# A change to a kernel

A Trainium2 kernel in Tile for eight cores. Each change is traced through the code before it is run; then its result is given, and at the end why.

## The inputs

From the reference program:

~~~python
D_MODEL = 1024
BATCH = 1
SEQ = 1024
DEPTH = 1
D_MIX = D_MODEL
HEAD_DIM = 128
GM_HEADS = 4
GM_WIDTH = GM_HEADS * HEAD_DIM
GM_CHUNK = 128
DN_HEADS = 4
DN_DK = 128
DN_DV = 128
DN_KEY = DN_HEADS * DN_DK
DN_VAL = DN_HEADS * DN_DV
DN_CHUNK = 64
CONV_W = 4
D_IN = 2 * GM_WIDTH + 2 * DN_KEY + 2 * DN_VAL + 2 * DN_HEADS
N_EXPERTS = 32
TOP_K = 4
D_FF = D_MODEL
SWIGLU_LIMIT = 7.0
SWIGLU_ALPHA = 1.702
MOE_BLOCK = 128
EPS = 1e-6
kernel_name = "hymba_gmlp_gdn_moe_layer"
_drawn_inputs = setup_float32
def setup_float32(seed: int = 0) -> dict:
    key = jax.random.key(0)
    ks = jax.random.split(key, 20)
    f32 = jnp.float32
    nrm = lambda k, shape, scale: jax.random.normal(k, shape, f32) * scale
    gain = lambda k, shape: 1.0 + 0.02 * jax.random.normal(k, shape, f32)
    dt = jnp.exp(jax.random.uniform(ks[8], (DEPTH, DN_HEADS), f32, np.log(1e-3), np.log(1e-1)))
    return {
        "x": nrm(ks[0], (BATCH, SEQ, D_MODEL), 1.0),
        "norm_mix_g": gain(ks[1], (DEPTH, D_MODEL)),
        "w_in": nrm(ks[2], (DEPTH, D_MODEL, D_IN), D_MODEL ** -0.5),
        "gm_norm_g": gain(ks[3], (DEPTH, GM_HEADS, HEAD_DIM)),
        "gm_ws": nrm(ks[4], (DEPTH, GM_HEADS, GM_CHUNK, GM_CHUNK), GM_CHUNK ** -0.5),
        "gm_bs": gain(ks[5], (DEPTH, GM_HEADS, GM_CHUNK)),
        "dn_conv_w": nrm(ks[6], (DEPTH, CONV_W, 3 * DN_KEY), CONV_W ** -0.5),
        "dn_a_log": jnp.log(jax.random.uniform(ks[7], (DEPTH, DN_HEADS), f32, 1.0, 16.0)),
        "dn_dt_bias": dt + jnp.log(-jnp.expm1(-dt)),
        "dn_norm_g": gain(ks[9], (DEPTH, DN_DV)),
        "w_out": nrm(ks[10], (DEPTH, D_MIX, D_MODEL), D_MIX ** -0.5),
        "norm_ffn_g": gain(ks[11], (DEPTH, D_MODEL)),
        "router_w": nrm(ks[12], (DEPTH, D_MODEL, N_EXPERTS), D_MODEL ** -0.5),
        "router_b": nrm(ks[13], (DEPTH, N_EXPERTS), 0.01),
        "exp_w_gu": nrm(ks[14], (DEPTH, N_EXPERTS, D_MODEL, 2 * D_FF), D_MODEL ** -0.5),
        "exp_b_gu": nrm(ks[15], (DEPTH, N_EXPERTS, 2 * D_FF), 0.01),
        "exp_w_down": nrm(ks[16], (DEPTH, N_EXPERTS, D_FF, D_MODEL), D_FF ** -0.5),
        "exp_b_down": nrm(ks[17], (DEPTH, N_EXPERTS, D_MODEL), 0.01),
        "final_norm_g": gain(ks[18], (D_MODEL,)),
    }
def setup_float32(seed=0):
    import zlib
    import numpy as np
    out = dict(_drawn_inputs(seed))
    spreads = {}
    factors = {'gm_norm_g': 2.924, 'exp_b_gu': 8.0, 'exp_b_down': 8.0, 'final_norm_g': 2.9}
    for name, (base, spread) in spreads.items():
        noise = np.random.default_rng([zlib.crc32(name.encode()), seed]).standard_normal(out[name].shape)
        drawn = base * np.exp(spread * noise) if base else spread * noise
        out[name] = __import__('jax').numpy.asarray(drawn.astype(out[name].dtype))
    for name, factor in factors.items():
        out[name] = (out[name] * factor).astype(out[name].dtype)
    return out
def setup_inputs():
    return {k: jnp.asarray(v).astype(jnp.bfloat16) for k, v in setup_float32(0).items()}
~~~

## The kernel

This version passes the check below.

~~~python
import concourse.bass as bass
from concourse import mybir
F32 = mybir.dt.float32
BF = mybir.dt.bfloat16
U32 = mybir.dt.uint32
I32 = mybir.dt.int32
AF = mybir.ActivationFunctionType
OP = mybir.AluOpType
PSUM = bass.MemoryType.PSUM
GROUPS = [list(range(8))]
EPS = 1e-6
W = 256
NJ = W // 128
NEARLY = 5
NLATER = 3
TRASH = 1024
def input_shard_spec():
    ax = ("core_a", "core_b", "hbm")
    return {
        "exp_w_gu": (None, ax, None, None),
        "exp_b_gu": (None, ax, None),
        "exp_w_down": (None, ax, None, None),
    }
def kernel(tc, ins, outs):
    nc = tc.nc
    out = outs[0]
    V, A, G, T, S = nc.vector, nc.scalar, nc.gpsimd, nc.tensor, nc.sync
    pid = nc.partition_id()
    head = pid // 2
    half = pid % 2
    chunk = half * 4 + head
    hn_all = nc.dram_tensor("hn_all", [1024, 1024], BF)
    partial = [nc.dram_tensor(f"partial{n}", [1024 + 128, 512], BF) for n in range(2)]
    const_cm = tc.tile_pool(name="const", bufs=1)
    const = const_cm.__enter__()
    wpool_cm = tc.tile_pool(name="wexp", bufs=5)
    wpool = wpool_cm.__enter__()
    ps_cm = tc.tile_pool(name="ps", bufs=8, space=PSUM)
    psp = ps_cm.__enter__()
    def ps(shape, dt=F32):
        return psp.tile(shape, dt, name="psb", tag="psb")
    def cst(shape, dt, name):
        return const.tile(shape, dt, name=name, tag=name)
    tables = {"switch": None, "used": []}
    def nosync(first, then):
        tc.add_manual_dep(then.ins, first.ins.name,
                          mybir.DependencyInfo(mybir.DependencyClass.NoSync, mybir.DependencyReason.DATA),
                          reason="activation table")
    def table(name):
        sw = A.preload_act_table_set(name)
        for u in tables["used"]:
            nosync(u, sw)
        if tables["switch"] is not None:
            nosync(tables["switch"], sw)
        tables["switch"], tables["used"] = sw, []
    def act_fn(*args, **kw):
        r_ = A.activation(*args, **kw)
        nosync(tables["switch"], r_)
        tables["used"].append(r_)
        return r_
    def rsqrt(out_, in_, scale):
        p = out_.shape[0]
        act_fn(out_, in_, AF.Ln, bias=epsc[0:p, :], scale=scale)
        act_fn(out_, out_, AF.Exp, scale=-0.5)
    x = ins["x"]
    w3 = ins["w_in"][0].rearrange("(k p) c -> p k c", p=128)
    S1 = tc.tile_pool(name="s1", bufs=1)
    cur = [S1.__enter__()]
    def sb(shape, dt, name, tag=None):
        return cur[0].tile(shape, dt, name=name, tag=tag or name)
    wout = sb([128, 8, 1024], BF, "wout")
    act = sb([128, 3, 512], BF, "act")
    zg = sb([128, 4, 128], F32, "zg")
    mixT = sb([128, 8, 128], BF, "mixT")
    tri = sb([128, 128], F32, "tri")
    gtx = sb([128, 128], F32, "gtx")
    lvl = sb([128, 7, 128], BF, "lvl")
    ones_f = sb([128, 128], F32, "ones_f")
    flag = sb([128, 2], F32, "flag")
    vecs = sb([128, 32], F32, "vecs")
    alog = sb([128, 4], BF, "alog")
    dtb = sb([128, 4], BF, "dtb")
    ab = sb([128, 4, 2], F32, "ab")
    beta = sb([128, 4], F32, "beta")
    rwf = sb([128, 8, 32], F32, "rwf")
    SE = tc.tile_pool(name="se", bufs=1, side="right")
    cur[0] = SE.__enter__()
    xt = sb([128, 4, 1024], BF, "xt")
    for c in range(4):
        S.dma_start(xt[:, c, :], x[0, bass.ds(half * 512 + c * 128, 128), :])
    rows = sb([32, 128], BF, "rows")
    A.dma_start(rows[0:8, :], ins["norm_mix_g"][0].rearrange("(k p) -> k p", p=128))
    xh = sb([4, 1024], BF, "xh")
    V.memset(xh[:], 0.0)
    A.dma_start(xh[0:3, :], x[0, 509:512, :])
    A.dma_start(rows[8:12, :], ins["gm_bs"][0])
    cwsrc = ins["dn_conv_w"][0]
    for i in range(3):
        A.dma_start(rows[12 + 4 * i:16 + 4 * i, :], cwsrc[:, bass.ds(head * 128 + 512 * i, 128)])
    A.dma_start(rows[24:32, :], ins["norm_ffn_g"][0].rearrange("(k p) -> k p", p=128))
    wqkv = sb([128, 8, 3, 128], BF, "wqkv")
    for i in (1, 0, 2):
        S.dma_start(wqkv[:, :, i, :], w3[:, :, bass.ds(head * 128 + 1024 + 512 * i, 128)])
    wz = sb([128, 8, 130], BF, "wz")
    S.dma_start(wz[:, :, 0:128], w3[:, :, bass.ds(head * 128 + 2560, 128)])
    wab = sb([128, 8, 8], BF, "wab")
    S.dma_start(wab[:], w3[:, :, 3072:3080])
    G.dma_start(alog[:], ins["dn_a_log"][0:1, :].to_broadcast([128, 4]))
    G.dma_start(dtb[:], ins["dn_dt_bias"][0:1, :].to_broadcast([128, 4]))
    dng = sb([128, 128], BF, "dng")
    G.dma_start(dng[:], ins["dn_norm_g"][0:1, :].to_broadcast([128, 128]))
    wgm = sb([128, 8, 1024], BF, "wgm")
    for k in range(0, 8, 4):
        S.dma_start(wgm[:, k:k + 4, :], w3[:, k:k + 4, 0:1024])
    ws = sb([128, 4, 128], BF, "ws")
    S.dma_start(ws[:], ins["gm_ws"][0].rearrange("h t s -> t h s"))
    gmg = sb([128, 512], BF, "gmg")
    S.dma_start(gmg[:], ins["gm_norm_g"].rearrange("o h c -> o (h c)").to_broadcast([128, 512]))
    wo3 = ins["w_out"][0].rearrange("(k p) c -> p k c", p=128)
    for k in range(0, 8, 4):
        S.dma_start(wout[:, k:k + 4, :], wo3[:, k:k + 4, :])
    xo = cst([128, 1024], BF, "xo")
    S.dma_start(xo[:], x[0, bass.ds(chunk * 128, 128), :])
    rw = cst([128, 8, 32], BF, "rw")
    S.dma_start(rw[:], ins["router_w"][0].rearrange("(k p) e -> p k e", p=128))
    rb = cst([128, 32], BF, "rb")
    S.dma_start(rb[:], ins["router_b"][0:1, :].to_broadcast([128, 32]))
    fg = cst([128, 1024], BF, "fg")
    S.dma_start(fg[:], ins["norm_ffn_g"][0:1, :].to_broadcast([128, 1024]))
    bds = cst([32, 1024], BF, "bds")
    S.dma_start(bds[:], ins["exp_b_down"][0])
    bgu_r = cst([64, 128], BF, "bgu_r")
    S.dma_start(bgu_r[:], ins["exp_b_gu"][0].rearrange("e (m p) -> (e m) p", p=128))
    fing = cst([128, 1024], BF, "fing")
    S.dma_start(fing[:], ins["final_norm_g"].rearrange("(o d) -> o d", o=1).to_broadcast([128, 1024]))
    wexp = [[None] * 3 for _ in range(4)]
    def expert_part(n):
        e, i = n // 3, n % 3
        if i < 2:
            return ins["exp_w_gu"][0, e].rearrange("(k p) c -> p k c", p=128)[:, :, i * 1024:(i + 1) * 1024]
        return ins["exp_w_down"][0, e].rearrange("(k p) c -> p k c", p=128)
    def load_expert_part(n, pool, after=None):
        wtile = pool.tile([128, 8, 1024], BF, name="wexp", tag="wexp")
        if after is not None:
            G.tensor_copy(wtile[:, 0:8:4, 0:1], after)
        for k in range(0, 8, 4):
            S.dma_start(wtile[:, k:k + 4, :], expert_part(n)[:, k:k + 4, :])
        wexp[n // 3][n % 3] = wtile
    for n in range(NEARLY):
        load_expert_part(n, wpool)
    epsc = cst([128, 1], F32, "epsc")
    V.memset(epsc[:], EPS)
    table("natural_log_exp_and_others")
    ones_bf = cst([128, 128], BF, "ones_bf")
    V.memset(ones_bf[:], 1.0)
    id_bf = cst([128, 128], BF, "id_bf")
    G.affine_select(out=id_bf[:], in_=ones_bf[:], pattern=[[-1, 128]], compare_op=OP.is_equal,
                    fill=0.0, base=0, channel_multiplier=1)
    id_f = cst([128, 128], F32, "id_f")
    G.tensor_copy(id_f[:], id_bf[:])
    fl_i = sb([128, 8], F32, "fl_i")
    G.iota(fl_i[:], pattern=[[1, 8]], base=0, channel_multiplier=0, allow_small_or_imprecise_dtypes=True)
    V.tensor_copy(flag[:, 0:1], fl_i[:, bass.ds(half, 1)])
    V.memset(ones_f[:], 1.0)
    G.affine_select(out=tri[:], in_=ones_f[:], pattern=[[1, 128]], compare_op=OP.is_ge, fill=0.0,
                    base=0, channel_multiplier=-1)
    G.affine_select(out=gtx[:], in_=ones_f[:], pattern=[[-1, 128]], compare_op=OP.is_ge, fill=0.0,
                    base=-1, channel_multiplier=1)
    vecs_ps = ps([128, 32], BF)
    T.transpose(vecs_ps[:], rows[:], id_bf[0:32, 0:32])
    V.tensor_copy(vecs[:], vecs_ps[:])
    gmix, bs, cw, gffn = vecs[:, 0:8], vecs[:, 8:12], vecs[:, 12:24], vecs[:, 24:32]
    dg = sb([128, 3, 4, 128], BF, "dg")
    ss = sb([128, 8], F32, "ss")
    sq = sb([128, 2, 1024], BF, "sq")
    rr = sb([128, 4], F32, "rr")
    ssh = sb([4, 1], F32, "ssh")
    rrh = sb([4, 1], F32, "rrh")
    xT = sb([128, 8, 516], BF, "xT")
    for c in range(4):
        if c % 2:
            V.scalar_tensor_tensor(sq[:, 1, :], xt[:, c, :], 1.0, xt[:, c, :], OP.mult, OP.mult, accum_out=ss[:, c:c + 1])
        else:
            A.activation(sq[:, 0, :], xt[:, c, :], AF.Square, accum_out=ss[:, c:c + 1])
        rsqrt(rr[:, c:c + 1], ss[:, c:c + 1], 1.0 / 1024)
        V.tensor_scalar(xt[:, c, :], xt[:, c, :], rr[:, c:c + 1], None, OP.mult)
    A.activation(sq[0:4, 0, :], xh[:], AF.Square, accum_out=ssh[:])
    rsqrt(rrh[:], ssh[:], 1.0 / 1024)
    V.tensor_scalar(xh[:], xh[:], rrh[:], flag[0:4, 0:1], OP.mult, OP.mult)
    for k in range(8):
        pt = ps([128, 4, 128], BF)
        for c in range(4):
            T.transpose(pt[:, c, :], xt[:, c, k * 128:(k + 1) * 128], id_bf[:])
        if k % 2:
            A.activation(xT[:, k, 3:515], pt[:].rearrange("p c t -> p (c t)"), AF.Copy, scale=gmix[:, k:k + 1])
        else:
            V.tensor_scalar(xT[:, k, 3:515], pt[:].rearrange("p c t -> p (c t)"), gmix[:, k:k + 1], None, OP.mult)
    pth = ps([128, 8, 4], BF)
    for k in range(8):
        T.transpose(pth[:, k, :], xh[:, k * 128:(k + 1) * 128], id_bf[0:4, 0:4])
    V.tensor_tensor(xT[:, :, 0:3], pth[:, :, 0:3], gmix[:].unsqueeze(2).to_broadcast([128, 8, 3]), OP.mult)
    for i in (1, 0, 2):
        for j in range(4):
            G.tensor_scalar(dg[:, i, j, :], id_bf[:], cw[:, 4 * i + j:4 * i + j + 1], 0.5, OP.mult, OP.mult)
    V.memset(lvl[:], -1.0)
    for li in range(7):
        s_ = 1 << li
        nb = 64 // s_
        v_ = lvl[:, li, :].rearrange("p (b f) -> p b f", f=2 * s_)
        G.affine_select(out=v_, in_=v_, pattern=[[-2 * s_, nb], [0, 2 * s_]], compare_op=OP.is_ge, fill=0.0,
                        base=-s_, channel_multiplier=1)
        G.affine_select(out=v_, in_=v_, pattern=[[2 * s_, nb], [0, 2 * s_]], compare_op=OP.is_ge, fill=0.0,
                        base=2 * s_ - 1, channel_multiplier=-1)
        G.affine_select(out=v_, in_=v_, pattern=[[0, nb], [-1, 2 * s_]], compare_op=OP.is_ge, fill=0.0,
                        base=s_ - 1, channel_multiplier=0)
    pre = sb([128, 3, 516], BF, "pre")
    th = sb([128, 3, 512], BF, "th")
    G.tensor_copy(wz[:, :, 128:129], wab[:, :, bass.ds(head, 1)])
    G.tensor_copy(wz[:, :, 129:130], wab[:, :, bass.ds(head + 4, 1)])
    table("gelu_and_others")
    def project(i):
        pa = ps([128, 260])
        pb = ps([128, 256])
        for k in range(8):
            T.matmul(pa[:, 0:259], lhsT=wqkv[:, k, i, :], rhs=xT[:, k, 0:259], start=(k == 0), stop=(k == 7))
            T.matmul(pb[:], lhsT=wqkv[:, k, i, :], rhs=xT[:, k, 259:515], start=(k == 0), stop=(k == 7))
        A.activation(pre[:, i, 0:259], pa[:, 0:259], AF.Copy)
        V.tensor_copy(pre[:, i, 259:515], pb[:])
    def convolve(i):
        pc = ps([128, 512])
        for j in range(4):
            T.matmul(pc[:], lhsT=dg[:, i, j, :], rhs=pre[:, i, j:j + 512], start=(j == 0), stop=(j == 3))
        act_fn(th[:, i, :], pc[:], AF.Tanh)
        V.scalar_tensor_tensor(act[:, i, :], th[:, i, :], 1.0, pc[:], OP.add, OP.mult)
    zs = sb([128, 4, 128], F32, "zs")
    zt = sb([128, 4, 128], F32, "zt")
    def project_z(c):
        pz = ps([128, 130])
        for k in range(8):
            T.matmul(pz[:], lhsT=xT[:, k, 3 + c * 128:131 + c * 128], rhs=wz[:, k, :], start=(k == 0), stop=(k == 7))
        act_fn(zt[:, c, :], pz[:, 0:128], AF.Tanh, scale=0.5)
        V.scalar_tensor_tensor(zs[:, c, :], zt[:, c, :], 1.0, pz[:, 0:128], OP.add, OP.mult)
        V.tensor_copy(ab[:, c, :], pz[:, 128:130])
    project(1)
    project(0)
    convolve(1)
    project_z(0)
    project_z(1)
    convolve(0)
    project_z(2)
    project_z(3)
    act_fn(beta[:], ab[:, :, 1], AF.Tanh, scale=0.5)
    V.tensor_scalar(beta[:], beta[:], 0.5, 0.5, OP.mult, OP.add)
    project(2)
    convolve(2)
    qT, kT, vT = act[:, 0, :], act[:, 1, :], act[:, 2, :]
    dngh = sb([128, 128], F32, "dngh")
    G.tensor_scalar(dngh[:], dng[:], 0.5, None, OP.mult)
    G.tensor_tensor(zg[:], zs[:], dngh[:].unsqueeze(1).to_broadcast([128, 4, 128]), OP.mult)
    xTo = sb([128, 8, 128], BF, "xTo")
    G.tensor_copy(xTo[:], xT[:, :, bass.ds(head * 128 + 3, 128)])
    gu_ = sb([128, 512], BF, "gu_")
    gv_ = sb([128, 512], BF, "gv_")
    pv = ps([128, 512])
    pu = ps([128, 512])
    for k in range(8):
        T.matmul(pv[:], lhsT=xTo[:, k, :], rhs=wgm[:, k, 512:1024], start=(k == 0), stop=(k == 7))
    act_fn(gv_[:], pv[:], AF.Gelu)
    for k in range(8):
        T.matmul(pu[:], lhsT=xTo[:, k, :], rhs=wgm[:, k, 0:512], start=(k == 0), stop=(k == 7))
    act_fn(gu_[:], pu[:], AF.Gelu)
    gss = sb([128, 4], F32, "gss")
    gsq = sb([128, 512], BF, "gsq")
    G.tensor_tensor(gsq[:], gv_[:], gv_[:], OP.mult)
    V.tensor_reduce(out=gss[:], in_=gsq[:].rearrange("p (h c) -> p h c", c=128), op=OP.add, axis=mybir.AxisListType.X)
    table("natural_log_exp_and_others")
    rsqrt(gss[:], gss[:], 1.0 / 128)
    vn = sb([128, 512], BF, "vn")
    for h in range(4):
        hs = slice(h * 128, (h + 1) * 128)
        V.scalar_tensor_tensor(vn[:, hs], gv_[:, hs], gss[:, h:h + 1], gmg[:, hs], OP.mult, OP.mult)
    pw = ps([128, 4, 128], BF)
    for h in range(4):
        T.transpose(pw[:, h, :], ws[:, h, :], id_bf[:])
    wsT = sb([128, 4, 128], BF, "wsT")
    V.tensor_tensor(wsT[:], pw[:], tri[:].unsqueeze(1).to_broadcast([128, 4, 128]), OP.mult)
    def gmlp_tail():
        pg = ps([128, 4, 128])
        for h in range(4):
            T.matmul(pg[:, h, :], lhsT=wsT[:, h, :], rhs=vn[:, h * 128:(h + 1) * 128], start=True, stop=True)
        mixa = sb([128, 4, 128], BF, "mixa")
        for h in range(4):
            V.scalar_tensor_tensor(mixa[:, h, :], pg[:, h, :], bs[:, h:h + 1], gu_[:, h * 128:(h + 1) * 128], OP.add, OP.mult)
        pm = ps([128, 4, 128], BF)
        for h in range(4):
            T.transpose(pm[:, h, :], mixa[:, h, :], id_bf[:])
        A.activation(mixT[:, 0:4, :], pm[:], AF.Copy)
    gmlp_tail()
    G.tensor_tensor(rwf[:], rw[:], gffn[:].unsqueeze(2).to_broadcast([128, 8, 32]), OP.mult)
    bgu_ps = ps([128, 64], BF)
    T.transpose(bgu_ps[:], bgu_r[:], id_bf[0:64, 0:64])
    bgu = cst([128, 64], F32, "bgu")
    V.tensor_copy(bgu[:], bgu_ps[:])
    bup = bgu[:].rearrange("p (e i m) -> p e i m", e=4, i=2)[:, :, 1, :]
    V.tensor_scalar(bup, bup, 1.0, None, OP.add)
    SE.__exit__(None, None, None)
    wpool2_cm = tc.tile_pool(name="wexp2", bufs=NLATER, reuse_waits="tile", side="right")
    wpool2 = wpool2_cm.__enter__()
    SG = tc.tile_pool(name="sg", bufs=1, reuse_waits="tile", side="right")
    cur[0] = SG.__enter__()
    for n in range(NEARLY, NEARLY + NLATER - 1):
        load_expert_part(n, wpool2)
    aexp = sb([128, 4], F32, "aexp")
    act_fn(aexp[:], alog[:], AF.Exp)
    sp = sb([128, 4], F32, "sp")
    sp2 = sb([128, 4], F32, "sp2")
    hv = sb([128, 2], F32, "hv")
    V.tensor_scalar(hv[:, 0:1], aexp[:, bass.ds(head, 1)], -1.0, None, OP.mult)
    V.tensor_copy(hv[:, 1:2], dtb[:, bass.ds(head, 1)])
    V.tensor_scalar(sp[:], ab[:, :, 0], hv[:, 1:2], None, OP.add)
    V.scalar_tensor_tensor(sp2[:], sp[:], -1.0, sp[:], OP.mult, OP.min)
    act_fn(sp2[:], sp2[:], AF.Exp)
    act_fn(sp2[:], sp2[:], AF.Ln, bias=1.0)
    V.scalar_tensor_tensor(sp[:], sp[:], 0.0, sp2[:], OP.max, OP.add)
    gg = sb([128, 4], F32, "gg")
    V.tensor_scalar(gg[:], sp[:], hv[:, 0:1], None, OP.mult)
    gmb = sb([128, 8, 128], F32, "gmb")
    gm, gb = gmb[:, 0:4, :], gmb[:, 4:8, :]
    pd = ps([128, 4, 128])
    pgr = ps([128, 4, 128])
    for c in range(4):
        V.tensor_scalar(gm[:, c, :], gtx[:], gg[:, c:c + 1], None, OP.mult)
        T.matmul(pd[:, c, :], lhsT=gm[:, c, :], rhs=tri[:], start=True, stop=True)
    for c in range(4):
        G.tensor_scalar(gb[:, c, :], ones_f[:], gg[:, c:c + 1], None, OP.mult)
        T.matmul(pgr[:, c, :], lhsT=gb[:, c, :], rhs=tri[:], start=True, stop=True)
    pgc = ps([128, 8])
    T.matmul(pgc[:, 0:4], lhsT=tri[:], rhs=gg[:], start=True, stop=True)
    T.matmul(pgc[:, 4:8], lhsT=ones_f[:], rhs=gg[:], start=True, stop=True)
    gc = sb([128, 12], F32, "gc")
    V.tensor_copy(gc[:, 0:8], pgc[:])
    V.tensor_tensor(gc[:, 8:12], gc[:, 4:8], gc[:, 0:4], OP.subtract)
    eg = sb([128, 12], F32, "eg")
    act_fn(eg[:], gc[:], AF.Exp)
    dec = sb([128, 4, 128], F32, "dec")
    act_fn(dec[:], pd[:], AF.Exp)
    G.tensor_tensor(dec[:], dec[:], tri[:].unsqueeze(1).to_broadcast([128, 4, 128]), OP.mult)
    egr = sb([128, 4, 128], F32, "egr")
    act_fn(egr[:], pgr[:], AF.Exp)
    sqk = sb([128, 2, 512], BF, "sqk")
    pn = ps([128, 8])
    for i in (1, 0):
        V.tensor_tensor(sqk[:, i, :], act[:, i, :], act[:, i, :], OP.mult)
        for c in range(4):
            T.matmul(pn[:, i * 4 + c:i * 4 + c + 1], lhsT=sqk[:, i, c * 128:(c + 1) * 128], rhs=ones_bf[:, 0:1], start=True, stop=True)
    rqk = sb([128, 8], F32, "rqk")
    rsqrt(rqk[:], pn[:], 1.0)
    sig = sb([128, 4], F32, "sig")
    V.tensor_scalar(sig[:], rqk[:, 0:4], 128.0 ** -0.5, None, OP.mult)
    rk = rqk[:, 4:8]
    sc = sb([128, 12], F32, "sc")
    V.tensor_tensor(sc[:, 0:4], beta[:], rk, OP.mult)
    V.tensor_tensor(sc[:, 4:8], sc[:, 0:4], eg[:, 0:4], OP.mult)
    V.tensor_tensor(sc[:, 8:12], rk, eg[:, 8:12], OP.mult)
    pk = ps([128, 4, 128], BF)
    pv2 = ps([128, 4, 128], BF)
    for c in range(4):
        T.transpose(pk[:, c, :], kT[:, c * 128:(c + 1) * 128], id_bf[:])
    for c in range(4):
        T.transpose(pv2[:, c, :], vT[:, c * 128:(c + 1) * 128], id_bf[:])
    kb = sb([128, 4, 128], BF, "kb")
    rhs = sb([128, 4, 256], BF, "rhs")
    ak = sb([128, 4, 256], BF, "ak")
    kq = sb([128, 4, 2, 128], BF, "kq")
    LT = sb([128, 4, 128], BF, "LT")
    G.tensor_copy(kq[:, :, 1, :], qT.rearrange("p (c t) -> p c t", t=128))
    for c in range(4):
        if c % 2:
            A.activation(kb[:, c, :], pk[:, c, :], AF.Copy, scale=sc[:, c:c + 1])
        else:
            V.tensor_scalar(kb[:, c, :], pk[:, c, :], sc[:, c:c + 1], None, OP.mult)
    for g2 in range(2):
        pkb = ps([128, 2, 128], BF)
        for c in range(2):
            T.transpose(pkb[:, c, :], kb[:, 2 * g2 + c, :], id_bf[:])
        A.activation(kq[:, 2 * g2:2 * g2 + 2, 0, :], pkb[:], AF.Copy)
    for c in range(4):
        pG = ps([128, 256])
        T.matmul(pG[:], lhsT=kT[:, c * 128:(c + 1) * 128], rhs=kq[:, c, :, :].rearrange("p a t -> p (a t)"), start=True, stop=True)
        V.scalar_tensor_tensor(LT[:, c, :], pG[:, 0:128], rk[:, c:c + 1], dec[:, c, :], OP.mult, OP.mult)
        V.scalar_tensor_tensor(ak[:, c, 0:128], pG[:, 128:256], rk[:, c:c + 1], dec[:, c, :], OP.mult, OP.mult)
    DD = [[sb([128, 2, 2, 128], BF, f"DD{g2}{i}") for i in range(2)] for g2 in range(2)]
    Tn = [sb([128, 2, 128], BF, f"Tn{g2}") for g2 in range(2)]
    for g2 in range(2):
        G.tensor_copy(DD[g2][0][:].rearrange("p a c t -> p (a c) t"), id_bf[:].unsqueeze(1).to_broadcast([128, 4, 128]))
    for li in range(7):
        a_, b_ = li % 2, (li + 1) % 2
        for g2 in range(2):
            D, Dn = DD[g2][a_], DD[g2][b_]
            pt = ps([128, 2, 128])
            for c in range(2):
                T.matmul(pt[:, c, :], lhsT=LT[:, 2 * g2 + c, :], rhs=D[:, 0, c, :], start=True, stop=True)
            V.tensor_tensor(Tn[g2][:], pt[:], lvl[:, li, :].unsqueeze(1).to_broadcast([128, 2, 128]), OP.mult)
            pD = ps([128, 2, 2, 128])
            for c in range(2):
                T.matmul(pD[:, 1, c, :], lhsT=id_bf[:], rhs=D[:, 1, c, :], start=True, stop=False)
                T.matmul(pD[:, 1, c, :], lhsT=Tn[g2][:, c, :], rhs=D[:, 1, c, :], start=False, stop=True)
                if li < 6:
                    T.matmul(pD[:, 0, c, :], lhsT=id_bf[:], rhs=D[:, 0, c, :], start=True, stop=False)
                    T.matmul(pD[:, 0, c, :], lhsT=D[:, 1, c, :], rhs=Tn[g2][:, c, :], start=False, stop=True)
            if li < 6:
                A.activation(Dn[:], pD[:], AF.Copy)
            else:
                V.tensor_copy(Dn[:, 1, :, :], pD[:, 1, :, :])
    for c in range(4):
        V.tensor_scalar(rhs[:, c, 0:128], pk[:, c, :], sc[:, 4 + c:5 + c], None, OP.mult)
        V.tensor_scalar(ak[:, c, 128:256], pk[:, c, :], sc[:, 8 + c:9 + c], None, OP.mult)
        V.tensor_scalar(rhs[:, c, 128:256], pv2[:, c, :], beta[:, c:c + 1], None, OP.mult)
    qd = sb([128, 4, 128], F32, "qd")
    G.tensor_tensor(qd[:], qT.rearrange("p (c t) -> p c t", t=128), egr[:], OP.mult)
    wu = sb([128, 4, 256], BF, "wu")
    Q = sb([128, 4, 128], BF, "Q")
    MT = sb([128, 4, 128], BF, "MT")
    st = sb([128, 5, 128], BF, "st")
    ph = sb([128, 4, 128], BF, "ph")
    V.memset(st[:, 0, :], 0.0)
    for c in range(4):
        pwu = ps([128, 256])
        T.matmul(pwu[:], lhsT=DD[c // 2][1][:, 1, c % 2, :], rhs=rhs[:, c, :], start=True, stop=True)
        A.activation(wu[:, c, :], pwu[:], AF.Copy)
        pq = ps([128, 256])
        T.matmul(pq[:], lhsT=wu[:, c, 0:128], rhs=ak[:, c, :], start=True, stop=True)
        V.scalar_tensor_tensor(MT[:, c, :], id_f[:], eg[:, 4 + c:5 + c], pq[:, 128:256], OP.mult, OP.subtract)
        V.tensor_tensor(Q[:, c, :], qd[:, c, :], pq[:, 0:128], OP.subtract)
        pst = ps([128, 128])
        T.matmul(pst[:], lhsT=ak[:, c, 128:256], rhs=wu[:, c, 128:256], start=True, stop=(c == 0))
        if c:
            T.matmul(pst[:], lhsT=MT[:, c, :], rhs=st[:, c, :], start=False, stop=True)
        A.activation(st[:, c + 1, :], pst[:], AF.Copy)
    st_all = sb([128, 8, 128], BF, "st_all", "kq")
    with tc.collective(replica_groups=GROUPS, shared_outs=[st_all[:]], sems=1) as cc:
        (recv,) = cc.sems
        inc = cc.remote_dma_broadcast_einops(st_all[:], st[:, 4, :], remote_sem=recv, repeat="R p f -> S p R f")
        cc.wait_inc(recv, inc, acquire=[st_all[:]])
    R = sb([128, 4, 128], BF, "R", "LT")
    po = ps([128, 4, 128])
    for c in range(4):
        T.matmul(po[:, c, :], lhsT=ak[:, c, 0:128], rhs=wu[:, c, 128:256], start=(c == 0), stop=False)
        T.matmul(po[:, c, :], lhsT=Q[:, c, :], rhs=st[:, c, :], start=False, stop=False)
    for c in range(1, 4):
        if c == 1:
            G.tensor_copy(ph[:, 0, :], id_bf[:])
        pp = ps([128, 128])
        T.matmul(pp[:], lhsT=MT[:, c - 1, :], rhs=ph[:, c - 1, :], start=True, stop=True)
        A.activation(ph[:, c, :], pp[:], AF.Copy)
        pr = ps([128, 128])
        T.matmul(pr[:], lhsT=ph[:, c, :], rhs=Q[:, c, :], start=True, stop=True)
        V.tensor_copy(R[:, c, :], pr[:])
    s_in = sb([128, 128], BF, "s_in")
    V.tensor_scalar(s_in[:], st_all[:, bass.ds(head * 2, 1), :].rearrange("p a f -> p (a f)"), flag[:, 0:1], None, OP.mult)
    for c in range(4):
        T.matmul(po[:, c, :], lhsT=(R if c else Q)[:, c, :], rhs=s_in[:], start=False, stop=(c == 3))
    oss = sb([128, 4], F32, "oss")
    osq = sb([128, 4, 128], F32, "osq", "egr")
    for c in range(4):
        A.activation(osq[:, c, :], po[:, c, :], AF.Square, scale=sig[:, c:c + 1], accum_out=oss[:, c:c + 1])
    rsqrt(oss[:], oss[:], 1.0 / 128)
    V.tensor_tensor(oss[:], oss[:], sig[:], OP.mult)
    snd = sb([128, 4, 2, 128], BF, "snd", "rhs")
    for c in range(4):
        V.scalar_tensor_tensor(snd[:, c, :, :], po[:, c, :].unsqueeze(1).to_broadcast([128, 2, 128]), oss[:, c:c + 1],
                               zg[:, c, :].unsqueeze(1).to_broadcast([128, 2, 128]), OP.mult, OP.mult)
    rcv = sb([128, 8, 128], BF, "rcv", "qd")
    with tc.collective(replica_groups=GROUPS, shared_outs=[rcv[:]], sems=1) as cc:
        (recv,) = cc.sems
        inc = cc.remote_dma_broadcast_einops(rcv[:], snd[:].rearrange("p c a f -> p (c a) f"), remote_sem=recv,
                                             rearrange="R p S f -> S p R f")
        cc.wait_inc(recv, inc, acquire=[rcv[:]])
    ph1 = [ps([128, 512]) for _ in range(2)]
    for n in range(2):
        for k in range(4):
            T.matmul(ph1[n][:], lhsT=mixT[:, k, :], rhs=wout[:, k, n * 512:(n + 1) * 512], start=(k == 0), stop=False)
    mixb = sb([128, 4, 128], BF, "mixb", "kb")
    V.tensor_copy(mixb[:].unsqueeze(2), rcv[:].rearrange("p (h a) f -> p h a f", a=2)[:, :, bass.ds(half, 1), :])
    zero = sb([128, 4, 128], BF, "zero", "wu")
    G.tensor_scalar(zero[:], mixb[:], 0.0, None, OP.mult)
    for n in range(2):
        S.dma_start(partial[n][:, :].rearrange("(c p) f -> p c f", p=128),
                    zero[:].rearrange("p h f -> p (h f)").unsqueeze(1).to_broadcast([128, 9, 512]))
    pm2 = ps([128, 4, 128], BF)
    for h in range(4):
        T.transpose(pm2[:, h, :], mixb[:, h, :], id_bf[:])
    V.tensor_copy(mixT[:, 4:8, :], pm2[:])
    h1 = cst([128, 1024], F32, "h1")
    hs2 = cst([128, 2], F32, "hs2")
    hss = cst([128, 1], F32, "hss")
    hsq = sb([128, 1024], BF, "hsq", "dec")
    hT = sb([128, 8, 128], F32, "hT", "gmb")
    for n in range(2):
        for k in range(4, 8):
            T.matmul(ph1[n][:], lhsT=mixT[:, k, :], rhs=wout[:, k, n * 512:(n + 1) * 512], start=False, stop=(k == 7))
    for n in range(2):
        ns = slice(n * 512, (n + 1) * 512)
        V.tensor_tensor(h1[:, ns], ph1[n][:], xo[:, ns], OP.add)
        A.activation(hsq[:, ns], h1[:, ns], AF.Square, accum_out=hs2[:, n:n + 1])
        pht = ps([128, 4, 128])
        for k in range(4):
            T.transpose(pht[:, k, :], h1[:, (4 * n + k) * 128:(4 * n + k + 1) * 128], id_f[:])
        A.activation(hT[:, 4 * n:4 * n + 4, :], pht[:], AF.Copy)
    V.tensor_tensor(hss[:], hs2[:, 0:1], hs2[:, 1:2], OP.add)
    rsqrt(hss[:], hss[:], 1.0 / 1024)
    hn = sb([128, 1024], BF, "hn", "sqk")
    V.scalar_tensor_tensor(hn[:], h1[:], hss[:], fg[:], OP.mult, OP.mult)
    plg = ps([128, 32])
    for k in range(8):
        T.matmul(plg[:], lhsT=hT[:, k, :], rhs=rwf[:, k, :], start=(k == 0), stop=(k == 7))
    lg = sb([128, 32], F32, "lg")
    V.scalar_tensor_tensor(lg[:], plg[:], hss[:], rb[:], OP.mult, OP.add)
    m8 = sb([128, 8], F32, "m8")
    V.max(out=m8[:], in_=lg[:])
    nm = sb([128, 1], F32, "nm")
    V.tensor_scalar(nm[:], m8[:, 0:1], -1.0, None, OP.mult)
    V.memset(m8[:, 4:8], 3.0e38)
    rest = sb([128, 32], F32, "rest")
    V.match_replace(out=rest[:], in_to_replace=m8[:], in_values=lg[:], imm_value=-3.0e38)
    msk = sb([128, 32], F32, "msk")
    V.tensor_tensor(msk[:], rest[:], lg[:], OP.not_equal)
    ex = sb([128, 32], F32, "ex")
    act_fn(ex[:], lg[:], AF.Exp, bias=nm[:])
    exm = sb([128, 32], F32, "exm")
    den = sb([128, 1], F32, "den")
    V.scalar_tensor_tensor(exm[:], ex[:], 1.0, msk[:], OP.mult, OP.mult, accum_out=den[:])
    V.reciprocal(den[:], den[:])
    gate = sb([128, 32], F32, "gate")
    V.tensor_scalar(gate[:], exm[:], den[:], None, OP.mult)
    g_all = cst([128, 8, 32], F32, "g_all")
    with tc.collective(replica_groups=GROUPS, shared_outs=[hn_all[:, :], g_all[:]], sems=2) as cc:
        r1, r2 = cc.sems
        i2 = cc.remote_dma_broadcast_einops(g_all[:], gate[:], remote_sem=r2, repeat="R p f -> S p R f")
        i1 = cc.remote_dma_broadcast_einops(hn_all[:, :], hn[:], remote_sem=r1, repeat="R p f -> S (R p) f")
        cc.wait_inc(r2, i2, acquire=[g_all[:]])
        cc.wait_inc(r1, i1, acquire=[hn_all[:, :]])
    pgt = ps([32, 128])
    T.transpose(pgt[:], gate[:], id_f[:])
    gT = cst([32, 128], BF, "gT")
    A.activation(gT[:], pgt[:], AF.Copy)
    SG.__exit__(None, None, None)
    S1.__exit__(None, None, None)
    M1 = tc.tile_pool(name="moe", bufs=1, reuse_waits="tile")
    mp = M1.__enter__()
    M2 = tc.tile_pool(name="moe2", bufs=2, reuse_waits="tile")
    mp2 = M2.__enter__()
    def mb(shape, dt, name):
        return mp.tile(shape, dt, name=name, tag=name)
    gl = mb([128, 8, 4], F32, "gl")
    V.tensor_copy(gl[:], g_all[:, :, bass.ds(pid * 4, 4)])
    iow = mb([128, 128], F32, "iow")
    G.iota(iow[:], pattern=[[1, 128]], base=0, channel_multiplier=0, allow_small_or_imprecise_dtypes=True)
    iow_b = mb([128, 128], BF, "iow_b")
    G.tensor_copy(iow_b[:], iow[:])
    pio = mb([128, 1], F32, "pio")
    G.iota(pio[:], pattern=[[0, 1]], base=0, channel_multiplier=1, allow_small_or_imprecise_dtypes=True)
    pio_t = mb([128, 1], F32, "pio_t")
    G.tensor_scalar(pio_t[:], pio[:], float(TRASH), None, OP.add)
    tio = mb([128, 8], F32, "tio")
    G.iota(tio[:], pattern=[[1, 8]], base=0, channel_multiplier=0, allow_small_or_imprecise_dtypes=True)
    ustr = mb([128, 128], BF, "ustr")
    G.affine_select(out=ustr[:], in_=ones_bf[:], pattern=[[1, 128]], compare_op=OP.is_ge, fill=0.0,
                    base=-1, channel_multiplier=-1)
    mk = mb([128, 8, 4], BF, "mk")
    V.tensor_scalar(mk[:], gl[:], 0.0, None, OP.is_gt)
    ppos = ps([128, 8, 4])
    T.matmul(ppos[:], lhsT=ustr[:], rhs=mk[:], start=True, stop=False)
    for t in range(7):
        T.matmul(ppos[:, t + 1:8, :], lhsT=ones_bf[:], rhs=mk[:, t:t + 1, :].to_broadcast([128, 7 - t, 4]),
                 start=False, stop=(t == 6))
    pcnt = ps([128, 4])
    for t in range(8):
        T.matmul(pcnt[:], lhsT=ones_bf[:], rhs=mk[:, t, :], start=(t == 0), stop=(t == 7))
    cn = mb([128, 4], F32, "cn")
    cni = mb([128, 4], I32, "cni")
    V.tensor_scalar(cn[:], pcnt[:], float(W), 1.0, OP.min, OP.max)
    V.tensor_copy(cni[:], cn[:])
    nj1 = mb([128, 8, 4], F32, "nj1")
    pos = mb([128, 8, 4], F32, "pos")
    V.tensor_scalar(nj1[:], ppos[:], 128.0, None, OP.is_ge)
    V.scalar_tensor_tensor(pos[:], nj1[:], -128.0, ppos[:], OP.mult, OP.add)
    RR = mb([128, 8, 4, NJ, 4], BF, "RR")
    rsel = mb([128, 8, 4, NJ], F32, "rsel")
    G.tensor_tensor(rsel[:, :, :, 1], nj1[:], mk[:], OP.mult)
    G.tensor_tensor(rsel[:, :, :, 0], mk[:], rsel[:, :, :, 1], OP.subtract)
    for j in range(NJ):
        G.tensor_tensor(RR[:, :, :, j, 0], rsel[:, :, :, j], pio[:].unsqueeze(2).to_broadcast([128, 8, 4]), OP.mult)
        G.tensor_tensor(RR[:, :, :, j, 1], rsel[:, :, :, j], tio[:].unsqueeze(2).to_broadcast([128, 8, 4]), OP.mult)
        G.tensor_copy(RR[:, :, :, j, 2], rsel[:, :, :, j])
        G.tensor_tensor(RR[:, :, :, j, 3], rsel[:, :, :, j], gl[:], OP.mult)
    P = mb([128, 8, 4, 128], BF, "P")
    sl = mb([128, 4, NJ, 4], F32, "sl")
    idf = mb([128, 4, NJ, 2], F32, "idf")
    idx = mb([128, 4, NJ, 2], I32, "idx")
    hg = mb([128, 4, NJ], F32, "hg")
    tr = mb([128, 4, NJ], F32, "tr")
    psl = ps([128, 4, NJ, 4])
    def route(e):
        for t in range(8):
            V.tensor_scalar(P[:, t, e, :], iow_b[:], pos[:, t, e:e + 1], None, OP.is_equal)
            T.matmul(psl[:, e], lhsT=P[:, t, e, :], rhs=RR[:, t, e], start=(t == 0), stop=(t == 7))
        V.tensor_copy(sl[:, e], psl[:, e])
        V.scalar_tensor_tensor(idf[:, e, :, 0], sl[:, e, :, 1], 128.0, sl[:, e, :, 0], OP.mult, OP.add)
        V.tensor_scalar(tr[:, e], sl[:, e, :, 2], -1.0, 1.0, OP.mult, OP.add)
        V.scalar_tensor_tensor(idf[:, e, :, 1], tr[:, e], pio_t[:], idf[:, e, :, 0], OP.mult, OP.add)
        V.tensor_copy(idx[:, e], idf[:, e])
        V.tensor_scalar(hg[:, e], sl[:, e, :, 3], 1.0 / 1.702, None, OP.mult)
    sh = lambda eng, ap, i: ap.shape_from_register(eng.shape_register(i))
    gb_ = [mb([128, W], BF, f"g_{i}") for i in range(2)]
    ub_ = [mb([128, W], BF, f"u_{i}") for i in range(2)]
    sb_ = [mb([128, W], BF, f"s_{i}") for i in range(2)]
    yT = mb([128, 8, W], BF, "yT")
    for i in range(2):
        for t_ in (gb_[i], ub_[i], sb_[i]):
            G.memset(t_[:], 0.0)
    G.memset(yT[:], 0.0)
    table("silu_and_others")
    Xg, XT, HT = {}, {}, {}
    def gather(e):
        for j in range(NJ):
            Xg[e, j] = mp2.tile([128, 1024], BF, name="Xg", tag="Xg", bufs=4)
            G.indirect_dma_start(out=Xg[e, j][:], out_offset=None, in_=hn_all[:, :],
                                 in_offset=bass.IndirectOffsetOnAxis(ap=idx[:, e, j, 0:1].bitcast(U32), axis=0))
    def turn_in(e):
        XT[e] = mp2.tile([128, 8, W], BF, name="XT", tag="XT")
        for j in range(NJ):
            px = ps([128, 8, 128], BF)
            for k in range(8):
                T.transpose(px[:, k, :], Xg[e, j][:, k * 128:(k + 1) * 128], id_bf[:])
            V.tensor_copy(XT[e][:, 0:4, j * 128:(j + 1) * 128], px[:, 0:4, :])
            A.activation(XT[e][:, 4:8, j * 128:(j + 1) * 128], px[:, 4:8, :], AF.Copy)
    def gate_up(e, m):
        if m == 0:
            for eng in (T, A, V):
                val = eng.value_load(cni[0:1, e:e + 1], min_val=1, max_val=W)
                eng.move_shape([eng.shape_register(e)], [[(1, val)]])
            HT[e] = mp2.tile([128, 8, W], BF, name="HT", tag="HT")
        pgu = ps([128, 2, W])
        for i in range(2):
            for k in range(8):
                T.matmul(sh(T, pgu[:, i, :], e), lhsT=wexp[e][i][:, k, m * 128:(m + 1) * 128], rhs=sh(T, XT[e][:, k, :], e),
                         start=(k == 0), stop=(k == 7))
        g_, u_, s_ = gb_[m % 2], ub_[m % 2], sb_[m % 2]
        V.tensor_scalar(sh(V, g_[:], e), sh(V, pgu[:, 0, :], e), bgu[:, e * 16 + m:e * 16 + m + 1], 7.0, OP.add, OP.min)
        A.activation(sh(A, u_[:], e), sh(A, pgu[:, 1, :], e), AF.Identity, bias=bgu[:, e * 16 + 8 + m:e * 16 + 9 + m])
        act_fn(sh(A, s_[:], e), sh(A, g_[:], e), AF.Silu, scale=1.702)
        V.tensor_scalar(sh(V, u_[:], e), sh(V, u_[:], e), 8.0, -6.0, OP.min, OP.max)
        V.tensor_tensor(HT[e][:, m, :], u_[:], s_[:], OP.mult)
    def down(e, m):
        py = ps([128, W])
        for k in range(8):
            T.matmul(sh(T, py[:], e), lhsT=wexp[e][2][:, k, m * 128:(m + 1) * 128], rhs=sh(T, HT[e][:, k, :], e),
                     start=(k == 0), stop=(k == 7))
        A.activation(sh(A, yT[:, m, :], e), sh(A, py[:], e), AF.Copy)
    def turn_out(e, n):
        for j in range(NJ):
            pt = ps([128, 4, 128], BF)
            for k in range(4):
                T.transpose(pt[:, k, :], yT[:, 4 * n + k, j * 128:(j + 1) * 128], id_bf[:])
            ysb = mp2.tile([128, 512], BF, name="ysb", tag="ysb", bufs=4)
            V.tensor_scalar(ysb[:], pt[:].rearrange("p k f -> p (k f)"), hg[:, e, j:j + 1], None, OP.mult)
            G.indirect_dma_start(out=partial[n][:, :], out_offset=bass.IndirectOffsetOnAxis(ap=idx[:, e, j, 1:2].bitcast(U32), axis=0),
                                 in_=ysb[:], in_offset=None, compute_op=OP.add)
    route(0)
    gather(0)
    route(1)
    gather(1)
    turn_in(0)
    for e in range(4):
        for m in range(8):
            gate_up(e, m)
            if m == 2 and e:
                for n in range(2):
                    turn_out(e - 1, n)
            if e == 0 and m in (1, 3):
                route(2 + m // 2)
                if m == 1:
                    load_expert_part(NEARLY + NLATER - 1, wpool2, after=P[:, 0:2, 2, 0:1])
        for n in {0: (8, 9), 1: (10, 11)}.get(e, ()):
            load_expert_part(n, wpool)
        if e < 3:
            turn_in(e + 1)
        if e < 2:
            gather(e + 2)
        if e == 3:
            pieces = wpool.tile([128, 2, 8, 512], BF, name="pieces", tag="wexp")
            done = tc.collective(replica_groups=GROUPS, shared_outs=[pieces[:]], sems=2)
            cc = done.__enter__()
        for m in range(8):
            down(e, m)
            if e == 3 and m in (5, 7):
                n = m // 7
                turn_out(e, n)
                inc = cc.remote_dma_broadcast_einops(pieces[:, n], partial[n][0:1024, :], remote_sem=cc.sems[n],
                                                     rearrange="R (S p) f -> S p R f")
                cc.wait_inc(cc.sems[n], inc, acquire=[pieces[:, n]])
    done.__exit__(None, None, None)
    h2 = mb([128, 1024], F32, "h2")
    fs2 = mb([128, 2], F32, "fs2")
    fss = mb([128, 1], F32, "fss")
    fsq = mb([128, 2, 512], F32, "fsq")
    table("natural_log_exp_and_others")
    for n in range(2):
        ns = slice(n * 512, (n + 1) * 512)
        pf = ps([128, 512])
        T.matmul(pf[:], lhsT=gT[:], rhs=bds[:, ns], start=True, stop=False)
        for r in range(8):
            T.matmul(pf[:], lhsT=id_bf[:], rhs=pieces[:, n, r, :], start=False, stop=(r == 7))
        V.tensor_tensor(h2[:, ns], h1[:, ns], pf[:], OP.add)
        A.activation(fsq[:, n, :], h2[:, ns], AF.Square, accum_out=fs2[:, n:n + 1])
    V.tensor_tensor(fss[:], fs2[:, 0:1], fs2[:, 1:2], OP.add)
    rsqrt(fss[:], fss[:], 1.0 / 1024)
    fo = mb([128, 1024], BF, "fo")
    V.scalar_tensor_tensor(fo[:], h2[:], fss[:], fing[:], OP.mult, OP.mult)
    f_all = wpool.tile([128, 8, 1024], BF, name="wexp", tag="wexp")
    with tc.collective(replica_groups=GROUPS, shared_outs=[f_all[:]], sems=1) as cc:
        (recv,) = cc.sems
        inc = cc.remote_dma_broadcast_einops(f_all[:], fo[:], remote_sem=recv, repeat="R p f -> S p R f")
        cc.wait_inc(recv, inc, acquire=[f_all[:]])
    for a in range(2):
        for h in range(4):
            S.dma_start(out[0, (a * 4 + h) * 128:(a * 4 + h + 1) * 128, :], f_all[:, 2 * h + a, :])
    M2.__exit__(None, None, None)
    M1.__exit__(None, None, None)
    wpool2_cm.__exit__(None, None, None)
    ps_cm.__exit__(None, None, None)
    wpool_cm.__exit__(None, None, None)
    const_cm.__exit__(None, None, None)
~~~

## The check

Each version is built for the chip and then run in the instruction-level simulator with its race detector on. The run must end, and the outputs must be finite and agree with the reference within bounds. A version can fail by a data race, a semaphore race, a deadlock, NaN or inf, wrong values, a read of memory that it has not written, or a refusal by the build. The simulator fills memory that was never written with NaN and refuses most reads of bytes that still belong to an earlier tile. Tile gives a tile its slot at its first write; tiles of one tag take their slots in the order in which the code first writes them, while other ready work may be reordered; a deadlock over slots is found when the kernel is built.

## Change 1, to the kernel above

~~~diff
--- before.py
+++ after.py
@@ -1,5 +1,6 @@
 import concourse.bass as bass
 from concourse import mybir
+from concourse.libnrt import PhysicalAddress, get_dma_mask_from_physical, logical_to_physical_core_id
 F32 = mybir.dt.float32
 BF = mybir.dt.bfloat16
 U32 = mybir.dt.uint32
@@ -612,11 +613,11 @@
         V.tensor_copy(idx[:, e], idf[:, e])
         V.tensor_scalar(hg[:, e], sl[:, e, :, 3], 1.0 / 1.702, None, OP.mult)
     sh = lambda eng, ap, i: ap.shape_from_register(eng.shape_register(i))
-    gb_ = [mb([128, W], BF, f"g_{i}") for i in range(2)]
-    ub_ = [mb([128, W], BF, f"u_{i}") for i in range(2)]
-    sb_ = [mb([128, W], BF, f"s_{i}") for i in range(2)]
+    gb_ = [mb([128, W], BF, f"g_{i}") for i in range(3)]
+    ub_ = [mb([128, W], BF, f"u_{i}") for i in range(3)]
+    sb_ = [mb([128, W], BF, f"s_{i}") for i in range(3)]
     yT = mb([128, 8, W], BF, "yT")
-    for i in range(2):
+    for i in range(3):
         for t_ in (gb_[i], ub_[i], sb_[i]):
             G.memset(t_[:], 0.0)
     G.memset(yT[:], 0.0)
@@ -646,12 +647,15 @@
             for k in range(8):
                 T.matmul(sh(T, pgu[:, i, :], e), lhsT=wexp[e][i][:, k, m * 128:(m + 1) * 128], rhs=sh(T, XT[e][:, k, :], e),
                          start=(k == 0), stop=(k == 7))
-        g_, u_, s_ = gb_[m % 2], ub_[m % 2], sb_[m % 2]
+        g_, u_, s_ = gb_[m % 3], ub_[m % 3], sb_[m % 3]
         V.tensor_scalar(sh(V, g_[:], e), sh(V, pgu[:, 0, :], e), bgu[:, e * 16 + m:e * 16 + m + 1], 7.0, OP.add, OP.min)
         A.activation(sh(A, u_[:], e), sh(A, pgu[:, 1, :], e), AF.Identity, bias=bgu[:, e * 16 + 8 + m:e * 16 + 9 + m])
         act_fn(sh(A, s_[:], e), sh(A, g_[:], e), AF.Silu, scale=1.702)
         V.tensor_scalar(sh(V, u_[:], e), sh(V, u_[:], e), 8.0, -6.0, OP.min, OP.max)
-        V.tensor_tensor(HT[e][:, m, :], u_[:], s_[:], OP.mult)
+        if m:
+            product(e, m - 1)
+    def product(e, m):
+        V.tensor_tensor(HT[e][:, m, :], ub_[m % 3][:], sb_[m % 3][:], OP.mult)
     def down(e, m):
         py = ps([128, W])
         for k in range(8):
@@ -678,6 +682,8 @@
             if m == 2 and e:
                 for n in range(2):
                     turn_out(e - 1, n)
+            if m == 7:
+                product(e, 7)
             if e == 0 and m in (1, 3):
                 route(2 + m // 2)
                 if m == 1:
@@ -702,9 +708,11 @@
                 cc.wait_inc(cc.sems[n], inc, acquire=[pieces[:, n]])
     done.__exit__(None, None, None)
     h2 = mb([128, 1024], F32, "h2")
+    h2g = mb([128, 1024], F32, "h2g")
     fs2 = mb([128, 2], F32, "fs2")
     fss = mb([128, 1], F32, "fss")
     fsq = mb([128, 2, 512], F32, "fsq")
+    fo = mb([128, 1024], BF, "fo")
     table("natural_log_exp_and_others")
     for n in range(2):
         ns = slice(n * 512, (n + 1) * 512)
@@ -714,15 +722,23 @@
             T.matmul(pf[:], lhsT=id_bf[:], rhs=pieces[:, n, r, :], start=False, stop=(r == 7))
         V.tensor_tensor(h2[:, ns], h1[:, ns], pf[:], OP.add)
         A.activation(fsq[:, n, :], h2[:, ns], AF.Square, accum_out=fs2[:, n:n + 1])
+        V.tensor_tensor(h2g[:, ns], h2[:, ns], fing[:, ns], OP.mult)
     V.tensor_tensor(fss[:], fs2[:, 0:1], fs2[:, 1:2], OP.add)
     rsqrt(fss[:], fss[:], 1.0 / 1024)
-    fo = mb([128, 1024], BF, "fo")
-    V.scalar_tensor_tensor(fo[:], h2[:], fss[:], fing[:], OP.mult, OP.mult)
+    V.tensor_scalar(fo[:, 0:512], h2g[:, 0:512], fss[:], None, OP.mult)
+    A.activation(fo[:, 512:1024], h2g[:, 512:1024], AF.Copy, scale=fss[:])
     f_all = wpool.tile([128, 8, 1024], BF, name="wexp", tag="wexp")
     with tc.collective(replica_groups=GROUPS, shared_outs=[f_all[:]], sems=1) as cc:
         (recv,) = cc.sems
-        inc = cc.remote_dma_broadcast_einops(f_all[:], fo[:], remote_sem=recv, repeat="R p f -> S p R f")
-        cc.wait_inc(recv, inc, acquire=[f_all[:]])
+        for arm in tc.SwitchCoreId([mybir.EngineType.Pool]):
+            rank = arm.logical % 8
+            phys = [logical_to_physical_core_id(arm.logical - rank + r, arm.node_id_4, trn_type="TRN2") for r in range(8)]
+            to = PhysicalAddress.from_phys(phys[0], node_id=arm.node_id_4)
+            mask = get_dma_mask_from_physical(arm.pa.phys, phys[0])
+            cc.remote_dma(f_all[:, rank, :], fo[:], remote_sem=recv, pid=to.pnc, routing_id=to.rid, dma_engine_mask=mask)
+            if rank == 0:
+                inc = sum(bin(get_dma_mask_from_physical(p, phys[0])).count("1") for p in phys)
+                cc.wait_inc(recv, inc, acquire=[f_all[:]])
     for a in range(2):
         for h in range(4):
             S.dma_start(out[0, (a * 4 + h) * 128:(a * 4 + h + 1) * 128, :], f_all[:, 2 * h + a, :])
~~~

### Trace

1. The hunks, in the diff's order.
   - The import adds three physical-address helpers.
   - `gb_`, `ub_`, `sb_` grow from 2 to 3 tiles each in pool `moe`, and the memset loop goes to `range(3)`.
   - `gate_up` indexes them by `m % 3`. Its last Vector multiply moves into `product(e, m)`, called with `m - 1`.
   - The expert loop calls `product(e, 7)` at `m == 7`.
   - `h2g` (float32, 4096 bytes per partition) is new, and `fo` is declared earlier.
   - The output scaling becomes an `h2g` multiply per half, then a Vector half and a Scalar half.
   - The final broadcast into `f_all` becomes a `SwitchCoreId` on Pool with one `remote_dma` per core to `phys[0]`. The wait sits under `if rank == 0`.

2. Space on the left, in bytes per partition.
   - `const`: xo, fg, bds and fing 8192; rw 512; rb 64; bgu_r 256; epsc 32; ones_bf and id_bf 512; id_f 512; bgu 256; h1 4096; hs2 and hss 64; g_all 1024; gT 256. That makes 15776.
   - `wexp` is 5 × 16384 = 81920 and `wexp2` is 3 × 16384 = 49152.
   - `moe2`: Xg 8192, XT 8192, HT 8192, ysb 4096, so 28672.
   - `moe` up to `tr`: P 8192, iow 512, RR 512, iow_b, ustr and rsel 256 each, and the small tiles, together 10912. Then nine buffers of 512 (4608), yT 4096, h2 4096, h2g 4096, fs2 and fss 64, fsq 4096, fo 2048. Total 34016.
   - The sum is 15776 + 81920 + 49152 + 28672 + 34016 = 209536. The Trainium skill's SBUF page leaves about 208 KiB (212992) on trn2 after descriptor scratch. About 3,300 bytes remain, so the growth of 5632 fits.

3. Does the delayed product meet a buffer that has been rewritten?
   - Trip m=0 writes index 0 of all three sets, with no product.
   - Trip m=1 writes index 1, then `product(e, 0)` reads `ub_[0]`, `sb_[0]`.
   - Trip m=3 writes index 0 again. Its last reader, `product(e, 0)`, was traced two trips earlier, so the write-after-read dependency points backwards.
   - Trip m=4 writes index 1 and calls `product(e, 3)` on index 0.
   - Trip m=7 writes index 1 and calls `product(e, 6)` on index 0. Then `if m == 7: product(e, 7)` reads index 1.
   - The next expert's m=0 writes index 0, last read by `product(e, 6)`. No reuse overtakes a reader.

4. Is every row of `HT[e]` written before `down` reads it? Products 0 to 6 run inside trips 1 to 7, and product 7 runs before `for m in range(8): down(e, m)`. `HT[e]` is bound in trip m=0, and its first write is `product(e, 0)` in trip 1. HT has two slots. `HT[2]` takes over `HT[0]`'s slot, whose last reader `down(0, 7)` was traced before expert 2 began. No cycle arises.

5. Are all 256 columns of `ub_` and `sb_` initialised, when only `val` columns are written through the shape register? The product reads full tiles. `for i in range(3): for t_ in (gb_[i], ub_[i], sb_[i]): G.memset(t_[:], 0.0)` covers the third set as well. Tail columns hold zeros or old finite values. `down` reads only the register's width, and `hg` is zero for empty slots. This closes. `product` is defined after `gate_up` but before any call, so the name resolves.

6. The output arithmetic.
   - `h2g[:, ns]` is written from `h2[:, ns]` and `fing[:, ns]`, both for n=0 and n=1, before either read.
   - `V.tensor_scalar(fo[:, 0:512], ..., fss[:], ...)` uses a [128, 1] scalar.
   - `A.activation(fo[:, 512:1024], ..., AF.Copy, scale=fss[:])` uses a per-partition scale, which the Trainium skill's ScalarE page allows as a pointer operand.
   - All operands are in SBUF and start at partition 0. The result is h2·fing·fss, as before, with float32 in between.
   - The two halves are disjoint, and Tile makes the send wait for both engines. No fault here.

7. Rows and indices of the gather. Core `rank` sends its `fo` to `f_all[:, rank, :]`. `chunk = half * 4 + head` with pid = 2·head + half, and the output loop maps `f_all[:, 2 * h + a, :]` to chunk a·4 + h. For rank 3, h=1 and a=1, so chunk 5, rows 640 to 767. The map is right provided `arm.logical % 8` equals pid. The helpers' bodies are left out.

8. Does the wait on rank 0 count what arrives? `inc` is the sum over eight senders of the bits of `get_dma_mask_from_physical(p, phys[0])`. Each sender passes the mask of `arm.pa.phys` to `phys[0]`, the same function. If each engine in a mask adds one, the total equals `inc`, so the wait is for the full count and no partial count meets it. `recv` serves only this collective. How `remote_dma` increments is not printed, but the two expressions agree.

9. Who writes `f_all` on ranks 1 to 7?
   - The destination is always `to = PhysicalAddress.from_phys(phys[0], ...)`, with `pid=to.pnc, routing_id=to.rid`, and `phys[0]` is the group's first core.
   - Trip rank=0: core 0 writes slice 0 of its own `f_all`. Trip rank=3: core 3 writes slice 3 of core 0's. Trip rank=7: core 7 writes slice 7 of core 0's.
   - No send names core 1 to core 7. The removed line had `repeat="R p f -> S p R f"`, which delivered to every S.

10. What was removed with it? The old `cc.wait_inc(recv, inc, acquire=[f_all[:]])` ran on every core. Now `if rank == 0:` guards it. On ranks 1 to 7 there is neither an arrival nor an acquire.

11. Is the read of `f_all` guarded in the same way? No. `S.dma_start(out[0, ...], f_all[:, 2 * h + a, :])` is outside the switch, with no core condition, so all eight cores issue all eight copies. On rank 5, a=0, h=0 reads `f_all[:, 0, :]`, which no instruction and no peer wrote under that name.

12. What lies in those bytes? `f_all` is the eleventh tile of tag `wexp` in `wpool`: parts 0 to 4, parts 8 to 11, `pieces`, then `f_all`, over five slots. Its slot therefore held an expert-weight part. The bytes are not NaN-filled memory but an earlier tile's weights, and the check refuses such a read. If it were tolerated, those cores' `out` would hold weights instead of the layer's result.

13. Could this be harmless because only core 0's output matters? Nothing printed limits the check to one core, and the refusal concerns the read itself. The line that picks which cores' outputs are compared is left out, as is how the simulator treats bytes declared in `shared_outs` but not acquired. Those two leave some room for a pass.

14. Could core 0 hang or race? Its wait is met by all eight sends, and its later S copies follow the acquire through Tile's dependencies. The other cores wait on nothing more, so no cycle appears.

15. Weighing. The product pipeline, the space and the scaled halves close. The gather is sound for core 0 only. On the other seven cores the copies to `out` read a tile that nothing filled, on every schedule. The forecast is a refused read of an earlier tile's bytes, with wrong values on those cores behind it.

Verdict before the run: it reads memory that it has not written, or goes out of bounds (chance of passing: 30 in 100).

### Result

The version read memory that it had not written, or went out of bounds.

~~~text
concourse.bass_interp.WorkerFailure: Worker process crashed during simulation: 4 (exit code 1), 6 (exit code 1)
Worker 4 raised RuntimeError: Attempt to read data for sbuf tensor wexp_2772 (id: 202) accessed memory that's potentially conflicting with
- wexp_1511 (line 144, id: 165)
(The other workers' errors are in this exception's `raised`, and on stderr.)
~~~

## Trying a fix

Steps 9 to 12 found it: on worker 4 `wexp_2772` (id 202) is `f_all`, unreceived, and `wexp_1511` (id 165) an earlier `wexp` tile; worker 6 exited too. All cores copy `out`, so a repair must deliver everywhere; gating the copies would leave seven outputs unwritten.

~~~diff
--- before.py
+++ after.py
@@ -731,13 +731,6 @@
     with tc.collective(replica_groups=GROUPS, shared_outs=[f_all[:]], sems=1) as cc:
         (recv,) = cc.sems
-        for arm in tc.SwitchCoreId([mybir.EngineType.Pool]):
-            rank = arm.logical % 8
-            phys = [logical_to_physical_core_id(arm.logical - rank + r, arm.node_id_4, trn_type="TRN2") for r in range(8)]
-            to = PhysicalAddress.from_phys(phys[0], node_id=arm.node_id_4)
-            mask = get_dma_mask_from_physical(arm.pa.phys, phys[0])
-            cc.remote_dma(f_all[:, rank, :], fo[:], remote_sem=recv, pid=to.pnc, routing_id=to.rid, dma_engine_mask=mask)
-            if rank == 0:
-                inc = sum(bin(get_dma_mask_from_physical(p, phys[0])).count("1") for p in phys)
-                cc.wait_inc(recv, inc, acquire=[f_all[:]])
+        inc = cc.remote_dma_broadcast_einops(f_all[:], fo[:], remote_sem=recv, repeat="R p f -> S p R f")
+        cc.wait_inc(recv, inc, acquire=[f_all[:]])
     for a in range(2):
         for h in range(4):
~~~

Each core again receives all eight slices of `f_all`, and its copies to `out` wait for the full count, 2 from each of eight senders, 16. The delayed products, the third buffer set and the split scaling stay. Space is unchanged at 209536 bytes of about 208 KiB. What remains is a second fault in those kept parts, which the crash could have hidden; the trace closes them, so a pass is likely. Chance of passing: 91 in 100.

The patched version passed the check.

The patched version passed; it was not run on a chip. The patch cures the fault by restoring the push to every core, and gives up the gather to core 0: the physical-address import is left unused. "a repair must deliver everywhere" is too strong: copying to `out` on core 0 alone would also end the refused read, and no run shows whether the check would accept that.

## Why change 1 failed

The rule that decides the case comes from the check: most reads of bytes that still belong to an earlier tile are refused. Before the change, the line with `repeat="R p f -> S p R f"` filled `f_all` on all eight cores, and the unconditional copies to `out` relied on that.

By the code alone and with no run on a chip, cores 1 to 7 of the failing version would store what the slot last held, expert weights, and core 0 the right rows, if the left-out helpers address as their names say.

The trace in hindsight. The forecast rests on the real cause. Steps 9, 11 and 12 decided it. The space sum 209536, the buffer indices and the count of eleven `wexp` tiles hold on recount. Step 2's words "Space on the left" are wrong for one pool: `wexp2` is declared with `side="right"`, so the sum is over both sides.

Step 10's "neither an arrival nor an acquire" and step 14's "The other cores wait on nothing more" are false in part: a reader after the join waits for the largest count over the arms, and the join pads the other arms up to it. There is still no data arrival on those cores. Step 10's "ran on every core" is loose as well: `cc.wait_inc` only declares that the count will come and holds no engine, and it is the later reads of `f_all` that wait for it.

Of step 13's doubts one is settled: undelivered `shared_outs` bytes are refused where they still belong to an earlier tile. Whether the outputs of cores 1 to 7 are compared stays open, since the patched version delivers to all of them. Steps 7 and 8 rested on helper bodies left out, and the patched version no longer calls those helpers, so its pass does not test them.

To carry over. When an all-core broadcast is replaced by sends that reach fewer cores, check every later read of the destination on the cores that no longer receive, and who writes those bytes there, since a slot reused under its tag holds an earlier tile.
